# A change to a kernel

A Trainium2 kernel in raw Bass. Each change is traced through the code before it is run; then its result is given, and at the end why.

## The inputs

From the reference program:

~~~python
D_MODEL = 1024
BATCH = 1
SEQ = 1024
DEPTH = 1
N_HEADS = 8
HEAD_DIM = 64
ATTN_WIDTH = N_HEADS * HEAD_DIM
IDX_HEADS = 8
IDX_DIM = 64
INDEX_TOPK_MAX = 256
CONV_WIDTH = 512
CONV_GROUPS = 8
CONV_K = 3
N_BRANCHES = 2
D_FF = 2816
FFN_CONV_K = 3
Q_BLOCK = 64
EPS = 1e-6
kernel_name = "hybrid_gated_dsa_shortconv_convffn"
SPLIT_SIZES = (
    ATTN_WIDTH,
    ATTN_WIDTH,
    ATTN_WIDTH,
    IDX_HEADS * IDX_DIM,
    IDX_DIM,
    IDX_HEADS,
    CONV_WIDTH,
    CONV_WIDTH,
    CONV_WIDTH,
    N_BRANCHES * D_MODEL,
)
IN_COLS = sum(SPLIT_SIZES)
_drawn_inputs = setup_inputs
def setup_inputs(seed: int = 0) -> dict:
    key = jax.random.key(seed)
    ks = jax.random.split(key, 16)
    f32 = jnp.float32
    def nrm(k, shape, scale):
        return jax.random.normal(k, shape, f32) * scale
    return {
        "x": jax.random.normal(ks[0], (BATCH, SEQ, D_MODEL), f32),
        "norm_mix_g": 1.0 + nrm(ks[1], (DEPTH, D_MODEL), 0.02),
        "w_in": nrm(ks[2], (DEPTH, D_MODEL, IN_COLS), D_MODEL ** -0.5),
        "b_gate": nrm(ks[3], (DEPTH, N_BRANCHES * D_MODEL), 0.02),
        "w_attn_out": nrm(ks[4], (DEPTH, ATTN_WIDTH, D_MODEL), ATTN_WIDTH ** -0.5),
        "conv_w": nrm(ks[5], (DEPTH, CONV_K, CONV_WIDTH), CONV_K ** -0.5),
        "w_conv_out": nrm(ks[6], (DEPTH, CONV_WIDTH, D_MODEL), CONV_WIDTH ** -0.5),
        "w_o": nrm(ks[7], (DEPTH, D_MODEL, D_MODEL), D_MODEL ** -0.5),
        "norm_ffn_g": 1.0 + nrm(ks[8], (DEPTH, D_MODEL), 0.02),
        "w_up": nrm(ks[9], (DEPTH, D_MODEL, 2 * D_FF), D_MODEL ** -0.5),
        "ffn_conv_w": nrm(ks[10], (DEPTH, FFN_CONV_K, 2 * D_FF), FFN_CONV_K ** -0.5),
        "w_down": nrm(ks[11], (DEPTH, D_FF, D_MODEL), D_FF ** -0.5),
        "norm_final_g": 1.0 + nrm(ks[12], (D_MODEL,), 0.02),
    }
def setup_inputs(seed=0):
    import zlib
    import numpy as np
    out = dict(_drawn_inputs(seed))
    spreads = {}
    factors = {'b_gate': 8.0, 'norm_ffn_g': 4.434, 'norm_final_g': 2.894}
    for name, (base, spread) in spreads.items():
        noise = np.random.default_rng([zlib.crc32(name.encode()), seed]).standard_normal(out[name].shape)
        drawn = base * np.exp(spread * noise) if base else spread * noise
        out[name] = __import__('jax').numpy.asarray(drawn.astype(out[name].dtype))
    for name, factor in factors.items():
        out[name] = (out[name] * factor).astype(out[name].dtype)
    return out
~~~

## The kernel

This version passes the check below. Parts that the changes do not touch are left out, as marked.

~~~python
from contextlib import ExitStack, contextmanager
import numpy as np
import concourse.bass as bass
from concourse import mybir
P = 128
D = 1024
S = 1024
DT = D // P
ST = S // P
NH = 8
HD = 64
PT_ = NH * HD // P
# ... lines 13 to 18 left out
HALF = 512
# ... lines 20 to 22 left out
PAIRS = ST * PT_
C_IKW = 0
C_IQ = 1
C_CONV = 5
# ... lines 27 to 42 left out
MASKED = -1e30
def mask_at(t):
    return P * t * (t + 1) // 2
def wide(w):
    return w // PT_ >= 4
def s_names(w):
# ... lines 49 to 59 stand in the diff
    order += [("v", 0)]
    for p in range(1, PT_):
        order += [("v", p), ("vt", p - 1)]
    order += [("ga", 0), ("vt", PT_ - 1)] + [("ga", e) for e in range(1, DT)]
    order += s_names(0) + s_names(1)
    for w in range(PAIRS + 1):
        t, p = divmod(w, PT_)
        a, b = (pt_names(w) if w < PAIRS else []), (s_names(w + 2) if w + 2 < PAIRS else [])
# ... lines 68 to 75 stand in the diff
        order += [("up", g, m) for m in range(4)] + [("dn", g - 1, e) for e in range(DT)]
    order += [("dn", FT // 2 - 1, e) for e in range(DT)]
    order += ["n2_sum", "n2_bc"]
    return {name: n for n, name in enumerate(order)}
# ... lines 80 to 92 stand in the diff
def build(nc, xT, wts, consts, outT, bc_dram, ga_dram):
    f32, f32r = mybir.dt.float32, mybir.dt.float32r
    ALU, ACT = mybir.AluOpType, mybir.ActivationFunctionType
    ds = bass.ds
    U = tickets()
    PLACE = places(U)
    scale = float(HD) ** -0.5
    iw_scale = float(NH) ** -0.5 * float(HD) ** -0.5
    KB = 1024
    base = 16512
    X = base
    Q = X + 64 * KB
    M = Q + 80 * KB
    W = M + 18 * KB
    G = W + 28 * KB
    Z = G + 8 * KB
    def at(name, shape, dt, where):
        return nc.alloc_sbuf_tensor_at(name, [P, *shape], dt, offset=where)
    w_raw = at("w_raw", [3, 8, P], f32, W)
    w_hi = at("w_hi", [2, 8, P], f32r, W + 12 * KB)
    w_lo = at("w_lo", [2, 8, P], f32r, W + 20 * KB)
    stage = at("stage", [2, S], f32, G)
    const = at("const", [N_CONST], f32, Z)
    ident = at("ident", [P], f32, Z + 1024)
    ones = at("ones", [P], f32, Z + 1536)
    small = at("small", [64], f32, Z + 2048)
    iw_tok = at("iw_tok", [ST, NH], f32, Z + 2304)
    negmax = at("negmax", [4], f32, Z + 2560)
    sums = at("sums", [2, NH], f32, Z + 2592)
    top8 = at("top8", [8], f32, Z + 2656)
    recips = at("recips", [2, NH], f32, Z + 2688)
    nrm_acc = at("nrm_acc", [S], f32, Z + 3 * KB)
# ... lines 125 to 135 stand in the diff
    conv_h = at("conv_h", [CT, S], f32, Q)
    conv_c = at("conv_c", [CT, S], f32, Q + 16 * KB)
    conv_b = at("conv_b", [CT, S], f32, Q + 32 * KB)
    cv_hi = at("cv_hi", [CT, S], f32r, Q + 48 * KB)
    cv_lo = at("cv_lo", [CT, S], f32r, Q + 64 * KB)
    q_raw = at("q_raw", [PT_, S], f32, Q)
    k_hi = at("k_hi", [PT_, S], f32r, Q + 16 * KB)
# ... lines 143 to 150 left out
    rc_tok = at("rc_tok", [2, PT_, P], f32, X + 28 * KB)
    pt_hi = at("pt_hi", [2, ST, 2, P], f32r, X + 32 * KB)
    pt_lo = at("pt_lo", [2, ST, 2, P], f32r, X + 48 * KB)
    at_hi = at("at_hi", [PT_, S], f32r, X + 32 * KB)
# ... lines 155 to 167 left out
    with ctx:
        pair = [ctx.enter_context(nc.psum_tensor(f"pair{i}", [P, S], f32)) for i in range(4)]
        def sem(name):
            return ctx.enter_context(nc.semaphore(name))
        const_in = sem("const_in")
        x_loaded = [sem(f"x_loaded{d}") for d in range(DT)]
        w_loaded = [sem(f"w_loaded{s}") for s in range(3)]
        w_hi_done, w_lo_done = sem("w_hi_done"), sem("w_lo_done")
        out_ready = sem("out_ready")
# ... lines 177 to 185 stand in the diff
        iq_hi_done = sem("iq_hi_done")
        score_step, causal_done = sem("score_step"), sem("causal_done")
        topk_step, mask_done = sem("topk_step"), sem("mask_done")
        conv_step, conv_hi_done, conv_lo_done = sem("conv_step"), sem("conv_hi_done"), sem("conv_lo_done")
        gc_done, co_copied, bc_done = sem("gc_done"), sem("co_copied"), sem("bc_done")
        bc_stored = [sem("bc_stored0"), sem("bc_stored1")]
        ga_stored = [sem("ga_stored0"), sem("ga_stored1")]
        k_staged, k_lo_done, v_staged, v_lo_done = sem("k_staged"), sem("k_lo_done"), sem("v_staged"), sem("v_lo_done")
        qs_hi_done, qs_lo_done = sem("qs_hi_done"), sem("qs_lo_done")
        first_max_done = sem("first_max_done")
        exp_done, recip_done = sem("exp_done"), sem("recip_done")
        rc_widened, at_scaled = sem("rc_widened"), sem("at_scaled")
        pt_hi_done, at_hi_done, at_lo_done = sem("pt_hi_done"), sem("at_hi_done"), sem("at_lo_done")
        gate_loaded = [sem("gate_loaded0"), sem("gate_loaded1")]
        merged, mg_hi_done, mg_lo_done = sem("merged"), sem("mg_hi_done"), sem("mg_lo_done")
        first_up_copied, first_up_scaled = sem("first_up_copied"), sem("first_up_scaled")
        tap2_done, tap1_done, tap0_done = sem("tap2_done"), sem("tap1_done"), sem("tap0_done")
        silu_done, ff_done, u_hi_done, u_lo_done = sem("silu_done"), sem("ff_done"), sem("u_hi_done"), sem("u_lo_done")
        result_gained = sem("result_gained")
        result_scaled = {"dve": sem("result_scaled_dve"), "pool": sem("result_scaled_pool")}
        out_stored = [sem("out_stored0"), sem("out_stored1")]
        block = ctx.enter_context(nc.Block())
        def wait_output(eng, name, more=0):
            eng.wait_ge(out_ready, U[name] + 1 + more)
        def wait_evacuated(eng, name, laps=0):
# ... lines 211 to 216 stand in the diff
        def freed(name):
            return evacuated[PLACE[name][0]]
        def logits_of(w, a):
            n = (w // PT_ + 1) * P
            return (("s", w, a), slice(0, n)) if wide(w) else (("s", w), slice(a * HALF, a * HALF + n))
        def transposed(name):
# ... lines 223 to 227 left out
            both = psum(name)[:].rearrange("p (a k q) -> p a k q", a=2, q=P)
# ... lines 229 to 241 left out
        def _(sp):
            def load_chunk(c, lap=None):
                if c >= 3:
                    sp.wait_ge(w_lo_done, c - 2 + (0 if lap is None else 12 * lap))
                src = wts[c] if lap is None else wts[ds(c + 12 * lap, 1)].rearrange("a p n -> p (a n)")
                sp.dma_start(w_raw[:, c % 3].rearrange("p a b -> p (a b)"), src).then_inc(w_loaded[c % 3], 16)
            sp.dma_start(const[:], consts).then_inc(const_in, 16)
            for d in range(DT):
# ... lines 250 to 257 stand in the diff
                        sp.wait_ge(bc_done, e + 1)
                        sp.dma_start(bc_dram[e], conv_c[:, 2 + e % 2]).then_inc(bc_stored[e % 2], 16)
                e = c - (C_GA + 5)
                if 0 <= e < DT:
                    wait_evacuated(sp, ("ga", e))
                    sp.dma_start(ga_dram[e], stage[:, e % 2]).then_inc(ga_stored[e % 2], 16)
            wait_evacuated(sp, s_names(PAIRS - 1)[-1])
            for n in range(2):
                sp.wait_ge(bc_stored[n], 16 * DT // 2)
                sp.wait_ge(ga_stored[n], 16 * DT // 2)
            for e in range(DT):
                if e >= 2:
                    sp.wait_ge(merged, e - 1)
# ... lines 271 to 277 stand in the diff
                load_chunk(c)
            with sp.Fori(0, 5) as i:
                for n in range(12):
                    load_chunk(C_FF + 6 + n, i)
            for d in range(DT):
                who = "dve" if d in result_of["dve"] else "pool"
                sp.wait_ge(result_scaled[who], result_of[who].index(d) + 1)
                sp.dma_start(outT[d], result[:, d]).then_inc(out_stored[d % 2], 16)
            for n in range(2):
                sp.wait_ge(out_stored[n], 16 * DT // 2)
        @block.tensor
        def _(pe):
            def take_pair(name, more=0, laps=0):
                if PLACE[name][1] > 1:
                    pe.wait_ge(evacuated[PLACE[name][0]], PLACE[name][1] - 1 + laps)
            def three(out, w_h, w_l, x_h, x_l, first, last):
                nc.tensor.matmul(out, w_h, x_h, start=first, stop=False)
# ... lines 295 to 310 stand in the diff
                per = 8 // len(names)
                for n, name in enumerate(names):
                    take_pair(name, laps=laps_psum)
                    product(name, c % 2, range(n * per, (n + 1) * per), x_h, x_l, each_k, between)
            def norm_sum(n):
# ... lines 316 to 320 left out
                for t in range(ST):
                    last = nc.tensor.matmul(psum(name)[:, t:t + 1], nrm_acc[:, t * P:(t + 1) * P], ones[:, 0:1],
                                            start=True, stop=True)
                last.then_inc(out_ready, 1)
# ... lines 325 to 335 stand in the diff
            def first_two(n, k):
                name = ("ikw", ("iq", 0))[n]
                if k == 0:
                    pe.wait_ge(w_lo_done, n + 1)
                for half in range(2):
                    cols = slice(half * HALF, (half + 1) * HALF)
                    last = three(psum(name)[:, cols], w_hi[:, n, k], w_lo[:, n, k],
                                 xn_hi[:, k, cols], xn_lo[:, k, cols], k == 0, k == DT - 1)
                if k == DT - 1:
                    last.then_inc(out_ready, 1)
            for k in range(DT):
                pe.wait_ge(gained_lo, k + 1)
                first_two(0, k)
                if k:
# ... lines 350 to 384 stand in the diff
                chunk(C_GROUP + 3 * j + 2, [("co", 2 * j), ("co", 2 * j + 1)],
                      lambda k: cv_hi[:, k], lambda k: cv_lo[:, k],
                      each_k=(lambda k: pe.wait_ge(conv_lo_done, k + 1)) if j == 0 else None)
            for p in range(PT_):
                chunk(C_Q + p, [("q", p)], *from_xn())
            for p in range(PT_):
                chunk(C_K + p, [("k", p)], *from_xn())
            def v_transposes(p):
                take_pair(("vt", p))
                wait_evacuated(pe, ("v", p))
                for t in range(ST):
                    last = nc.tensor.transpose(psum(("vt", p))[:, t * P:(t + 1) * P],
                                               stage[:, 0, t * P:(t + 1) * P], ident[:])
                last.then_inc(out_ready, 1)
# ... lines 399 to 406 left out
            def logits(w, a):
# ... lines 408 to 414 left out
                for k0 in range(0, (t + 1) * P, HALF):
                    k1 = min(k0 + HALF, (t + 1) * P)
                    last = three(psum(name)[:, c.start + k0:c.start + k1],
# ... lines 418 to 421 left out
            def transpose_probs(w, a):
# ... lines 423 to 427 left out
                for kb in range(w // PT_ + 1):
                    last = nc.tensor.transpose(psum(name)[:, c0 + kb * P:c0 + (kb + 1) * P],
# ... lines 430 to 432 left out
            def probs_times_v(w):
# ... lines 434 to 437 left out
                for kb in range(t + 1):
                    last = three(psum(("o", w))[:, 0:2 * P], v_hi[:, kb, p * P:(p + 1) * P],
# ... lines 440 to 443 left out
            def reciprocals(t):
                name = ("sums", t)
                take_pair(name)
                pe.wait_ge(rc_widened, t + 1)
                for p in range(PT_):
                    last = nc.tensor.transpose(psum(name)[:, p * P:(p + 1) * P], rc_wide[:, t % 2, p], ident[:])
                last.then_inc(out_ready, 1)
# ... lines 451 to 455 left out
            for w in range(PAIRS + 1):
                if w < PAIRS and wide(w):
                    for a in range(2):
                        transpose_probs(w, a)
                        if w + 2 < PAIRS:
                            logits(w + 2, a)
                elif w < PAIRS:
                    for a in range(2):
                        transpose_probs(w, a)
                    for a in range(2):
# ... lines 466 to 473 stand in the diff
            for e in range(DT):
                chunk(C_WO + e, [("wo", e)], lambda k: mg_hi[:, k], lambda k: mg_lo[:, k],
                      each_k=(lambda k: pe.wait_ge(mg_lo_done, k + 1)) if e == 0 else None)
            def up(g, m, c, more=None, laps=0):
                chunk(c + m, [("up", g, m)], lambda k: xm_hi[:, k], xm_lo,
                      each_k=(lambda k: pe.wait_ge(gained_lo, DT + k + 1)) if g == 0 and m == 0 else None,
                      lap=more, laps_psum=laps)
            def down(g, c, more=None, laps=0):
                pe.wait_ge(u_lo_done, 2 * g + 2 + (0 if more is None else 4 * more))
# ... lines 483 to 500 left out
        def _(act):
            A = nc.scalar
# ... lines 503 to 529 left out
            wait_output(act, "ikw")
            act.wait_ge(acc_done, DT)
            A.copy(stage[0:HD + NH, 0], psum("ikw")[0:HD + NH]).then_inc(freed("ikw"), 1)
            after(C_IKW)
            wait_output(act, ("iq", 0))
            A.copy(stage[:, 1], psum(("iq", 0))[:]).then_inc(freed(("iq", 0)), 1)
            after(C_IQ)
            sqrt(0)
            spread(0)
            after(C_IQ + 1)
# ... lines 540 to 546 stand in the diff
            act.dma_start(ik_lo[HD:P].bitcast(f32), ik_lo[0:HD].bitcast(f32)).then_inc(ik_copied[1], 16)
            for p in range(1, PT_):
                if p >= 2:
# ... lines 550 to 576 stand in the diff
                if n in (8, 11):
                    conv_hi((n - 8) // 3)
            for j in range(4):
# ... lines 580 to 648 left out
            def exponentials(w, a):
# ... lines 650 to 658 left out
                A.activation(x, x, ACT.Exp, scale=-1.0, bias=negmax[:, k:k + 1],
                             accum_out=sums[:, t % 2, c:c + 1]).then_inc(exp_done, 1)
            def probs_hi(name):
# ... lines 662 to 665 left out
                A.copy(place(pt_hi), src).then_inc(pt_hi_done, 1)
            def outputs(w):
# ... lines 668 to 670 left out
                cols = slice(t * P, (t + 1) * P)
                A.copy(q_raw[0:HD, p, cols], psum(name)[0:HD, 0:P])
                A.copy(q_raw[HD:P, p, cols], psum(name)[HD:P, P:2 * P]).then_inc(freed(name), 1)
            def reciprocals(t):
                wait_output(act, ("sums", t))
                if t >= 2:
# ... lines 677 to 689 stand in the diff
                    if n < len(names):
                        probs_hi(names[n])
                    if w + 1 < PAIRS:
# ... lines 693 to 701 stand in the diff
                if e % 2:
                    after(C_AO + e // 2)
            def h_ready(e):
# ... lines 705 to 771 left out
        def _(pool):
            G_ = nc.gpsimd
            def lo(c, lap=None):
                pool.wait_ge(w_hi_done, c + 1 + (0 if lap is None else 12 * lap))
                G_.tensor_tensor(w_lo[:, c % 2], w_raw[:, c % 3], w_hi[:, c % 2].bitcast(f32),
                                 ALU.subtract).then_inc(w_lo_done, 1)
            G_.memset(ident[:], 0.0).then_inc(ident_zero, 1)
            G_.memset(ones[:], 1.0).then_inc(fixed_ready, 1)
            G_.memset(mask[:, 0:mask_at(2)], 0.0).then_inc(ident_zero, 1)
            pool.wait_ge(ident_zero, 2)
            G_.affine_select(out=ident[:], in_=ident[:], compare_op=ALU.not_equal, fill=1.0, base=0,
                             pattern=[[-1, P]], channel_multiplier=1).then_inc(fixed_ready, 1)
            for t in range(2):
                diag = mask[:, mask_at(t) + t * P:mask_at(t + 1)]
                last = G_.affine_select(out=diag, in_=diag, compare_op=ALU.is_ge, fill=MASKED, base=0,
                                        pattern=[[-1, P]], channel_multiplier=1)
# ... lines 788 to 808 stand in the diff
                        G_.tensor_tensor(cv_lo[:, p], conv_b[:, p], cv_hi[:, p].bitcast(f32),
                                         ALU.subtract).then_inc(conv_lo_done, 1)
            for j in range(4):
                lo(C_GROUP + 3 * j + 4)
                for n in range(2):
# ... lines 814 to 816 left out
                    G_.tensor_tensor(conv_c[:, 2 + n], conv_c[:, 2 + n], conv_c[:, n],
                                     ALU.mult).then_inc(bc_done, 1)
# ... lines 819 to 823 left out
            for p in range(PT_):
# ... lines 825 to 827 left out
                G_.tensor_tensor(k_lo[:, p], stage[:, p % 2], k_hi[:, p].bitcast(f32),
                                 ALU.subtract).then_inc(k_lo_done, 1)
            def v_lo_part(p):
                pool.wait_ge(v_staged, p + 1)
                wait_evacuated(pool, ("vt", p))
                G_.tensor_tensor(v_lo[:, :, p * P:(p + 1) * P],
                                 stage[:, 1].rearrange("p (t c) -> p t c", c=P),
                                 v_hi[:, :, p * P:(p + 1) * P].bitcast(f32), ALU.subtract).then_inc(v_lo_done, 1)
# ... lines 836 to 843 left out
            def widen(t):
                pool.wait_ge(recip_done, t + 1)
                if t >= 2:
# ... lines 847 to 863 stand in the diff
                pool.wait_ge(u_hi_done, n)
                G_.tensor_tensor(u_lo[:, (g + 1) % 2, a], ff_t[:, 2 * a + 1], u_hi[:, (g + 1) % 2, a].bitcast(f32),
                                 ALU.subtract).then_inc(u_lo_done, 1)
# ... lines 867 to 882 left out
        def _(dve):
            V = nc.vector
            steps = {}
            def step(s, ins):
                steps[s.name] = steps.get(s.name, 0) + 1
                ins.then_inc(s, 1)
                dve.wait_ge(s, steps[s.name])
            def accumulate(n, d):
# ... lines 891 to 893 left out
                if d == 0:
                    if n:
                        wait_output(dve, f"n{n - 1}_sum")
                    V.tensor_copy(nrm_acc[:], stage[:, 0]).then_inc(acc_done, 1)
                else:
                    V.tensor_tensor(nrm_acc[:], nrm_acc[:], stage[:, d % 2], ALU.add).then_inc(acc_done, 1)
            def norm_rms(n):
                v, s, y, t = small[:, 0:8], small[:, 8:16], small[:, 16:24], small[:, 24:32]
# ... lines 902 to 908 stand in the diff
                dve.wait_ge(sqrt_done, n + 1)
                step(newton, V.reciprocal(y, s))
                step(newton, V.tensor_tensor(t, y, y, ALU.mult))
                step(newton, V.tensor_tensor(t, t, v, ALU.mult))
                step(newton, V.tensor_scalar(t, t, -0.5, 1.5, ALU.mult, ALU.add))
                step(newton, V.tensor_tensor(y, y, t, ALU.mult))
                if n == 0:
# ... lines 916 to 924 stand in the diff
                                       ALU.mult, ALU.subtract).then_inc(gained_lo, 1)
            dve.wait_ge(const_in, 16)
            for d in range(DT):
                gained_low(0, d, x_in, T_GMIX, xn_lo[:, d], xn_hi)
                accumulate(0, d)
            norm_rms(0)
            wait_evacuated(dve, "n0_bc")
            wait_evacuated(dve, "ikw")
            x = stage[0:HD + NH, 0]
            V.tensor_tensor(x, x, rrms[0][0:HD + NH], ALU.mult).then_inc(idx_scaled, 1)
            wait_evacuated(dve, ("iq", 0))
            V.tensor_tensor(stage[:, 1], stage[:, 1], rrms[0][:], ALU.mult).then_inc(idx_scaled, 1)
            def scale_iq(p):
                wait_output(dve, ("iq", p))
                if p == 3:
                    dve.wait_ge(idx_lo_done, 3)
                V.tensor_tensor(iq_raw[:, p % 2], psum(("iq", p))[:], rrms[0][:], ALU.mult).then_inc(freed(("iq", p)), 1)
            def iq_low(p):
                dve.wait_ge(iq_hi_done, p + 1)
                if p:
# ... lines 945 to 951 stand in the diff
                                       ALU.mult, ALU.mult).then_inc(x_scaled, 1)
            scale_iq(1)
            dve.wait_ge(ik_hi_done, 1)
            V.tensor_tensor(ik_lo[0:HD], stage[0:HD, 0], ik_hi[0:HD].bitcast(f32),
                            ALU.subtract).then_inc(idx_lo_done, 1)
            dve.wait_ge(gained_lo, DT)
            iq_low(0)
# ... lines 959 to 972 stand in the diff
                wait_evacuated(dve, ("dots", t, hh))
                r = rel[:, hh % 2, 0:(t + 1) * P]
                w = iw_tok[:, t, hh:hh + 1]
                if hh == 0:
                    step(score_step, V.tensor_scalar(score, r, w, None, ALU.mult))
                else:
                    step(score_step, V.scalar_tensor_tensor(score, r, w, score, ALU.mult, ALU.add))
            done_rounds = [0]
            def topk_rounds(t, rounds):
                score = mask[:, mask_at(t):mask_at(t + 1)]
                first = 2 * done_rounds[0]
                dve.wait_ge(causal_done, t - 1)
                for r in range(rounds):
                    if first or r:
                        dve.wait_ge(topk_step, first + 2 * r)
                    V.max(top8[:], score).then_inc(topk_step, 1)
                    dve.wait_ge(topk_step, first + 2 * r + 1)
                    V.match_replace(score, top8[:], score, TAKEN).then_inc(topk_step, 1)
                done_rounds[0] += rounds
                dve.wait_ge(topk_step, 2 * done_rounds[0])
            def choose(t):
                score = mask[:, mask_at(t):mask_at(t + 1)]
                V.tensor_scalar(score, score, UNCHOSEN, MASKED, ALU.is_gt, ALU.mult).then_inc(mask_done, 1)
            def convolve(p):
                for n in range(3):
                    wait_evacuated(dve, ("conv", 3 * p + n))
# ... lines 999 to 1001 left out
                step(conv_step, V.tensor_tensor(u, u, y, ALU.mult))
                step(conv_step, V.tensor_scalar(y, u, tap(2), None, ALU.mult))
                step(conv_step, V.scalar_tensor_tensor(y[:, 1:S], u[:, 0:S - 1], tap(1), y[:, 1:S], ALU.mult, ALU.add))
# ... lines 1005 to 1026 stand in the diff
                choose(t)
            dve.wait_ge(mask_done, ST - 2)
            def q_split(t):
                dve.wait_ge(qs_hi_done, t + 1)
                V.tensor_tensor(qs_lo[:, t % 2], q_raw[:, :, t * P:(t + 1) * P], qs_hi[:, t % 2].bitcast(f32),
                                ALU.subtract).then_inc(qs_lo_done, 1)
            def masked_max(w, a):
                t = w // PT_
                n = (t + 1) * P
                name, cols = logits_of(w, a)
# ... lines 1037 to 1149 left out
def pack(w_in, w_attn_out, w_conv_out, w_o, w_up, w_down):
    def cols(w, c0):
        return w[:, c0:c0 + P].reshape(-1, P, P).transpose(1, 0, 2)
    ikw = np.zeros((D, P), w_in.dtype)
# ... lines 1154 to 1178 left out
def kernel(**inputs):
# ... lines 1180 to 1195 left out
    ins = [nc.dram_tensor(n, v.shape, f32, kind="ExternalInput").ap() for n, v in arrays.items()]
# ... lines 1197 to 1203 left out
~~~

## The check

Each version is built for the chip and then run in the instruction-level simulator with its race detector on. The run must end, and the outputs must be finite and agree with the reference within bounds. A version can fail by a data race, a semaphore race, a deadlock, NaN or inf, wrong values, a read of memory that it has not written, or a refusal by the build. The simulator fills memory that was never written with NaN and refuses most reads of bytes that still belong to an earlier tile.

## Change 1, to the kernel above

~~~diff
--- before.py
+++ after.py
@@ -49,11 +49,23 @@
     return [("s", w, 0), ("s", w, 1)] if wide(w) else [("s", w)]
 def pt_names(w):
     return [("pt", w, 0), ("pt", w, 1)] if wide(w) else [("pt", w)]
+DOTS = [(t, h) for t in range(2, ST) for h in range(NH)]
+DOTS_ALONE = 6
+DOTS_BEFORE = [[0, 0, 1, 1, 1, 1, 2, 2], [2, 2, 1, 1, 1, 1, 1, 1], *[[1] * DT] * 3]
+MIXED = len(DOTS_BEFORE)
+assert DOTS_ALONE + sum(map(sum, DOTS_BEFORE)) == len(DOTS)
+def dots_before(n, k=None):
+    if n >= MIXED:
+        return []
+    if k is None:
+        return [d for j in range(DT) for d in dots_before(n, j)]
+    first = DOTS_ALONE + sum(map(sum, DOTS_BEFORE[:n])) + sum(DOTS_BEFORE[n][:k])
+    return DOTS[first:first + DOTS_BEFORE[n][k]]
 def tickets():
-    order = ["ikw", ("iq", 0), "n0_sum", "n0_bc", ("iq", 1), ("iq", 2), ("iq", 3), "iw_tok"]
-    order += [("dots", t, h) for t in range(2, 4) for h in range(NH)]
+    order = ["ikw", ("iq", 0), "n0_sum", "n0_bc", ("iq", 1), ("iq", 2), "iw_tok", ("iq", 3)]
+    order += [("dots", *d) for d in DOTS[:DOTS_ALONE]]
     for n in range(3 * CT):
-        order += [("dots", 4 + n, h) for h in range(NH) if 4 + n < ST] + [("conv", n)]
+        order += [("dots", *d) for d in dots_before(n)] + [("conv", n)]
     for j in range(4):
         order += [("gc", 2 * j), ("gc", 2 * j + 1), ("co", 2 * j), ("co", 2 * j + 1)]
     order += [("q", p) for p in range(PT_)] + [("k", p) for p in range(PT_)]
@@ -68,8 +80,8 @@
         order += a[:1] + b[:1] + a[1:] + b[1:]
         if w >= 1:
             order += [("o", w - 1)]
-        if w >= 1 and p == 0:
-            order += [("sums", t - 1)]
+        if (w >= 1 and p == 0 and w < PAIRS) or w == PAIRS - 1:
+            order += [("sums", t if w == PAIRS - 1 else t - 1)]
     order += [("ao", e) for e in range(DT)] + [("wo", e) for e in range(DT)]
     order += [("up", 0, 0), "n1_sum", ("up", 0, 1), "n1_bc", ("up", 0, 2), ("up", 0, 3)]
     for g in range(1, FT // 2):
@@ -80,13 +92,13 @@
 def places(numbers):
     where, held, turn = {}, [0] * 4, 0
     for name in numbers:
-        mixed = name[0] in ("dots", "conv") and (4 <= name[1] if name[0] == "dots" else name[1] < ST - 4)
-        if mixed:
-            pair = name[1] % 2 if name[0] == "conv" else 2 + name[2] % 2
+        if name[0] == "conv" and name[1] < MIXED:
+            pair = name[1] % 2
+            turn = 1 - pair
+        elif name[0] == "dots" and name[1:] not in DOTS[:DOTS_ALONE]:
+            pair = 2 + name[2] % 2
         else:
             pair, turn = turn, (turn + 1) % 4
-        if name == ("dots", 4, 0):
-            turn = 0
         held[pair] += 1
         where[name] = (pair, held[pair])
     return where
@@ -125,11 +137,11 @@
     xn_hi = at("xn_hi", [DT, S], f32r, X)
     xn_lo = at("xn_lo", [DT, S], f32r, X + 32 * KB)
     x_in = at("x_in", [DT, S], f32, Q)
-    nrm_diag = [at("nrm_diag0", [ST, P], f32, M + 2 * KB), at("nrm_diag1", [ST, P], f32, Q + 60 * KB)]
+    nrm_wide = [at("nrm_wide0", [ST, P], f32, M + 2 * KB), at("nrm_wide1", [ST, P], f32, Q + 60 * KB)]
     rrms = [at("rrms0", [S], f32, M + 6 * KB), at("rrms1", [S], f32, Q + 56 * KB)]
     iq_raw = at("iq_raw", [2, S], f32, M + 10 * KB)
-    iq_hi = at("iq_hi", [PT_, S], f32r, Q + 48 * KB)
-    iq_lo = at("iq_lo", [PT_, S], f32r, Q + 64 * KB)
+    iq_both = at("iq_both", [NH, S], f32r, Q + 48 * KB)
+    iq_lo = at("iq_lo", [2, S], f32r, Q + 32 * KB)
     ik_hi = at("ik_hi", [S], f32r, Q + 40 * KB)
     ik_lo = at("ik_lo", [S], f32r, Q + 44 * KB)
     rel = at("rel", [2, S], f32, G)
@@ -177,9 +189,11 @@
         evacuated = [sem(f"evacuated{i}") for i in range(4)]
         fixed_ready, ident_zero = sem("fixed_ready"), sem("ident_zero")
         square_done, acc_done, newton = sem("square_done"), sem("acc_done"), sem("newton")
-        var_done, sqrt_done, diag_done = sem("var_done"), sem("sqrt_done"), sem("diag_done")
+        var_done, sqrt_done, wide_done = sem("var_done"), sem("sqrt_done"), sem("wide_done")
         gained_hi, gained_lo = sem("gained_hi"), sem("gained_lo")
-        x_scaled, xn_hi_done, xn_lo_done = sem("x_scaled"), sem("xn_hi_done"), sem("xn_lo_done")
+        x_scaled, xn_hi_done = sem("x_scaled"), sem("xn_hi_done")
+        xn_lo_done = {"dve": sem("xn_lo_done_dve"), "pool": sem("xn_lo_done_pool")}
+        iq_moved = [[sem(f"iq{p}_{what}_moved") for what in ("odd_hi", "odd_lo", "even_lo")] for p in range(PT_)]
         idx_scaled, idx_lo_done = sem("idx_scaled"), sem("idx_lo_done")
         ik_hi_done = sem("ik_hi_done")
         ik_copied = [sem("ik_hi_copied"), sem("ik_lo_copied")]
@@ -211,6 +225,7 @@
             eng.wait_ge(evacuated[PLACE[name][0]], PLACE[name][1] + laps)
         def xm_lo(k):
             return xm_lo_parts[k // 4][:, k % 4]
+        xn_lo_of = {"dve": [1, 3, 6], "pool": [0, 2, 4, 5, 7]}
         result_of = {"dve": [0, 1, 3, 4, 6, 7], "pool": [2, 5]}
         def psum(name):
             return pair[PLACE[name][0]]
@@ -250,8 +265,19 @@
                 if d < 2:
                     load_chunk(d)
                 sp.dma_start(x_in[:, d], xT[d]).then_inc(x_loaded[d], 16)
+            def move_queries(p):
+                even, odd, low = iq_both[:, 2 * p].bitcast(f32), iq_both[:, 2 * p + 1].bitcast(f32), iq_lo[:, p % 2].bitcast(f32)
+                sp.wait_ge(iq_hi_done, p + 1)
+                sp.dma_start(odd[0:HD], even[HD:P]).then_inc(iq_moved[p][0], 16)
+                sp.wait_ge(idx_lo_done, p + 2)
+                sp.dma_start(odd[HD:P], low[HD:P]).then_inc(iq_moved[p][1], 16)
+                sp.wait_ge(iq_moved[p][0], 16)
+                sp.dma_start(even[HD:P], low[0:HD]).then_inc(iq_moved[p][2], 16)
             for c in range(2, C_AO + 5):
                 load_chunk(c)
+                if c in (6, 7, 8):
+                    for p in {6: (0, 1), 7: (2,), 8: (3,)}[c]:
+                        move_queries(p)
                 j, at_end = divmod(c - (C_GROUP + 2 + 5), 3)
                 if at_end == 0 and 0 <= j < 4:
                     for e in (2 * j, 2 * j + 1):
@@ -271,7 +297,7 @@
                 sp.dma_start(gate_in[:, e % 2, 0], ga_dram[e]).then_inc(gate_loaded[e % 2], 16)
                 sp.dma_start(gate_in[:, e % 2, 1], bc_dram[e]).then_inc(gate_loaded[e % 2], 16)
                 if e == 1:
-                    sp.wait_ge(at_scaled, ST)
+                    sp.wait_ge(at_scaled, ST - 1 + PT_)
                     for d in range(DT):
                         sp.dma_start(h[:, d], xT[d]).then_inc(x_loaded[d], 16)
             for c in range(C_AO + 5, C_FF + 6):
@@ -295,16 +321,23 @@
                 nc.tensor.matmul(out, w_h, x_l, start=False, stop=False)
                 return nc.tensor.matmul(out, w_l, x_h, start=False, stop=last)
             def product(name, slot, blocks, x_h, x_l, each_k=None, between=None):
-                assert between is None or len(blocks) == DT
-                for half in range(2):
-                    cols = slice(half * HALF, (half + 1) * HALF)
+                both = [slice(0, HALF), slice(HALF, S)]
+                def step(n, b, cols):
+                    return three(psum(name)[:, cols], w_hi[:, slot, b], w_lo[:, slot, b],
+                                 x_h(n)[:, cols], x_l(n)[:, cols], n == 0, n == len(blocks) - 1)
+                if between is None:
+                    for cols in both:
+                        for n, b in enumerate(blocks):
+                            if each_k is not None and cols == both[0]:
+                                each_k(n)
+                            last = step(n, b, cols)
+                else:
                     for n, b in enumerate(blocks):
-                        if each_k is not None and half == 0:
+                        between(n)
+                        if each_k is not None:
                             each_k(n)
-                        last = three(psum(name)[:, cols], w_hi[:, slot, b], w_lo[:, slot, b],
-                                     x_h(n)[:, cols], x_l(n)[:, cols], n == 0, n == len(blocks) - 1)
-                        if between is not None and n % 2 == 0:
-                            between(4 * half + n // 2)
+                        for cols in both:
+                            last = step(n, b, cols)
                 last.then_inc(out_ready, 1)
             def chunk(c, names, x_h, x_l, each_k=None, lap=None, laps_psum=0, between=None):
                 pe.wait_ge(w_lo_done, c + 1 + (0 if lap is None else 12 * lap))
@@ -325,11 +358,9 @@
             def norm_spread(n):
                 name = f"n{n}_bc"
                 take_pair(name)
-                pe.wait_ge(diag_done, n + 1)
-                for half in range(2):
-                    last = nc.tensor.matmul(psum(name)[:, half * HALF:(half + 1) * HALF], ones[:],
-                                            nrm_diag[min(n, 1)][:, 4 * half:4 * half + 4].rearrange("p a b -> p (a b)"),
-                                            start=True, stop=True)
+                pe.wait_ge(wide_done, n + 1)
+                for t in range(ST):
+                    last = nc.tensor.transpose(psum(name)[:, t * P:(t + 1) * P], nrm_wide[min(n, 1)][:, t], ident[:])
                 last.then_inc(out_ready, 1)
             def from_xn():
                 return (lambda k: xn_hi[:, k]), (lambda k: xn_lo[:, k])
@@ -350,35 +381,40 @@
                     first_two(1, k - 1)
             first_two(1, DT - 1)
             norm_sum(0)
-            chunk(C_IQ + 1, [("iq", 1)], *from_xn(), between=lambda n: norm_spread(0) if n == 4 else None)
-            for p in range(2, PT_):
-                chunk(C_IQ + p, [("iq", p)], *from_xn())
+            def xn_ready(k):
+                who = "dve" if k in xn_lo_of["dve"] else "pool"
+                pe.wait_ge(xn_lo_done[who], xn_lo_of[who].index(k) + 1)
+            chunk(C_IQ + 1, [("iq", 1)], *from_xn(), between=lambda n: norm_spread(0) if n == 5 else None)
+            chunk(C_IQ + 2, [("iq", 2)], *from_xn())
             take_pair("iw_tok")
             pe.wait_ge(idx_scaled, 1)
             for t in range(ST):
                 last = nc.tensor.transpose(psum("iw_tok")[:, t * NH:(t + 1) * NH],
                                            stage[HD:HD + NH, 0, t * P:(t + 1) * P], ident[HD:HD + NH, HD:HD + NH])
             last.then_inc(out_ready, 1)
+            chunk(C_IQ + 3, [("iq", 3)], *from_xn())
             for s in ik_copied:
                 pe.wait_ge(s, 16)
             def dots(t, hh):
                 name = ("dots", t, hh)
-                p, r = hh // 2, slice(HD * (hh % 2), HD * (hh % 2) + HD)
+                p = hh // 2
                 take_pair(name)
-                pe.wait_ge(idx_lo_done, p + 2)
+                for s in iq_moved[p]:
+                    pe.wait_ge(s, 16)
                 for k0 in range(0, (t + 1) * P, HALF):
                     cols = slice(k0, min(k0 + HALF, (t + 1) * P))
-                    q = slice(t * P, (t + 1) * P)
-                    last = three(psum(name)[:, cols], iq_hi[r, p, q], iq_lo[r, p, q],
-                                 ik_hi[r, cols], ik_lo[r, cols], True, True)
+                    q = iq_both[:, hh, t * P:(t + 1) * P]
+                    nc.tensor.matmul(psum(name)[:, cols], q, ik_hi[:, cols], start=True, stop=False)
+                    last = nc.tensor.matmul(psum(name)[:, cols], q, ik_lo[:, cols], start=False, stop=True)
                 last.then_inc(out_ready, 1)
-            for t in range(2, 4):
-                for hh in range(NH):
-                    dots(t, hh)
+            for d in DOTS[:DOTS_ALONE]:
+                dots(*d)
             for n in range(3 * CT):
+                def between(k):
+                    for d in dots_before(n, k):
+                        dots(*d)
                 chunk(C_CONV + n, [("conv", n)], *from_xn(),
-                      each_k=(lambda k: pe.wait_ge(xn_lo_done, k + 1)) if n == 0 else None,
-                      between=(lambda hh: dots(4 + n, hh)) if 4 + n < ST else None)
+                      each_k=xn_ready if n == 0 else None, between=between if n < MIXED else None)
             for j in range(4):
                 chunk(C_GROUP + 3 * j, [("gc", 2 * j)], *from_xn())
                 chunk(C_GROUP + 3 * j + 1, [("gc", 2 * j + 1)], *from_xn())
@@ -466,8 +502,10 @@
                         logits(w + 2, a)
                 if w >= 1:
                     probs_times_v(w - 1)
-                if w >= 1 and w % PT_ == 0:
+                if w >= 1 and w % PT_ == 0 and w < PAIRS:
                     reciprocals(w // PT_ - 1)
+                if w == PAIRS - 1:
+                    reciprocals(ST - 1)
             for j in range(4):
                 chunk(C_AO + j, [("ao", 2 * j), ("ao", 2 * j + 1)], lambda k: at_hi[:, k], lambda k: at_lo[:, k],
                       each_k=(lambda k: pe.wait_ge(at_lo_done, k + 1)) if j == 0 else None)
@@ -540,7 +578,7 @@
             act.wait_ge(idx_scaled, 1)
             A.copy(ik_hi[0:HD], stage[0:HD, 0]).then_inc(ik_hi_done, 1)
             act.wait_ge(idx_scaled, 2)
-            A.copy(iq_hi[:, 0], stage[:, 1]).then_inc(iq_hi_done, 1)
+            A.copy(iq_both[:, 0], stage[:, 1]).then_inc(iq_hi_done, 1)
             act.wait_ge(ik_hi_done, 1)
             act.dma_start(ik_hi[HD:P].bitcast(f32), ik_hi[0:HD].bitcast(f32)).then_inc(ik_copied[0], 16)
             act.wait_ge(idx_lo_done, 1)
@@ -550,27 +588,26 @@
                     wait_output(act, ("iq", p))
                     after(C_IQ + p)
                 wait_evacuated(act, ("iq", p))
-                A.copy(iq_hi[:, p], iq_raw[:, p % 2]).then_inc(iq_hi_done, 1)
+                A.copy(iq_both[:, 2 * p], iq_raw[:, p % 2]).then_inc(iq_hi_done, 1)
             def relu(t, hh):
                 name, n, number = ("dots", t, hh), (t + 1) * P, NH * (t - 2) + hh
                 wait_output(act, name)
                 if number >= 2:
                     act.wait_ge(score_step, number - 1)
                 A.activation(rel[:, hh % 2, 0:n], psum(name)[:, 0:n], ACT.Relu).then_inc(freed(name), 1)
-            for t in range(2, 4):
-                for hh in range(NH):
-                    relu(t, hh)
-                    if t == 2:
-                        act.wait_ge(x_scaled, hh + 1)
-                        A.copy(xn_hi[:, hh], x_in[:, hh]).then_inc(xn_hi_done, 1)
+            wait_output(act, ("iq", PT_ - 1))
+            for d in range(DT):
+                act.wait_ge(x_scaled, d + 1)
+                A.copy(xn_hi[:, d], x_in[:, d]).then_inc(xn_hi_done, 1)
+                if 1 <= d <= DOTS_ALONE:
+                    relu(*DOTS[d - 1])
             def conv_hi(p):
                 act.wait_ge(conv_step, 5 * (p + 1))
                 A.copy(cv_hi[:, p], conv_b[:, p]).then_inc(conv_hi_done, 1)
             for n in range(3 * CT):
                 p, which = divmod(n, 3)
-                if 4 + n < ST:
-                    for hh in range(NH):
-                        relu(4 + n, hh)
+                for d in dots_before(n):
+                    relu(*d)
                 wait_output(act, ("conv", n))
                 A.copy((conv_h, conv_c, conv_b)[which][:, p], psum(("conv", n))[:]).then_inc(freed(("conv", n)), 1)
                 after(C_CONV + n)
@@ -677,13 +714,20 @@
                     act.wait_ge(at_scaled, t - 1)
                 A.copy(rc_tok[:, t % 2].rearrange("p a b -> p (a b)"),
                        psum(("sums", t))[:, 0:PT_ * P]).then_inc(freed(("sums", t)), 1)
+            def attention_hi(p):
+                act.wait_ge(at_scaled, ST + p)
+                A.copy(at_hi[:, p], q_raw[:, p]).then_inc(at_hi_done, 1)
             q_split(0)
             exponentials(0, 0)
             exponentials(0, 1)
             for w in range(PAIRS + 2):
                 if w >= 2:
                     outputs(w - 2)
-                if w >= PT_ and w % PT_ == 1:
+                if w == PAIRS:
+                    reciprocals(ST - 1)
+                    attention_hi(0)
+                    attention_hi(1)
+                if PT_ <= w < PAIRS and w % PT_ == 1:
                     reciprocals(w // PT_ - 1)
                 names = pt_names(w) if w < PAIRS else []
                 for n in range(2):
@@ -693,9 +737,8 @@
                         exponentials(w + 1, n)
                 if w % PT_ == 0 and w // PT_ + 1 < ST:
                     q_split(w // PT_ + 1)
-            act.wait_ge(at_scaled, ST)
-            for p in range(PT_):
-                A.copy(at_hi[:, p], q_raw[:, p]).then_inc(at_hi_done, 1)
+            attention_hi(2)
+            attention_hi(3)
             for e in range(DT):
                 act.wait_ge(merged, e + 1)
                 A.copy(mg_hi[:, e], stage[:, e % 2]).then_inc(mg_hi_done, 1)
@@ -788,21 +831,19 @@
             last.then_inc(fixed_ready, 1)
             for c in range(C_CONV + 2):
                 lo(c)
-            for d in range(DT):
+            for d in xn_lo_of["pool"]:
                 pool.wait_ge(xn_hi_done, d + 1)
                 G_.tensor_tensor(xn_lo[:, d], x_in[:, d], xn_hi[:, d].bitcast(f32),
-                                 ALU.subtract).then_inc(xn_lo_done, 1)
+                                 ALU.subtract).then_inc(xn_lo_done["pool"], 1)
             def causal(t):
                 pool.wait_ge(score_step, NH * (t - 1))
                 diag = mask[:, mask_at(t) + t * P:mask_at(t + 1)]
                 G_.affine_select(out=diag, in_=diag, compare_op=ALU.is_ge, fill=ACAUSAL, base=0,
                                  pattern=[[-1, P]], channel_multiplier=1).then_inc(causal_done, 1)
-            causal(2)
-            causal(3)
             for c in range(C_CONV + 2, C_GROUP + 4):
                 lo(c)
-                if c < C_CONV + 6:
-                    causal(c - C_CONV + 2)
+                if C_CONV + 2 <= c < C_CONV + ST:
+                    causal(c - C_CONV)
                 if c in (C_CONV + 10, C_CONV + 13, C_GROUP + 2):
                     for p in {C_CONV + 10: (0,), C_CONV + 13: (1,), C_GROUP + 2: (2, 3)}[c]:
                         pool.wait_ge(conv_hi_done, p + 1)
@@ -847,17 +888,18 @@
                     wait_output(pool, ("sums", t - 2))
                 G_.tensor_copy(rc_wide[:, t % 2].rearrange("p a (b c) -> p (a b) c", c=HD),
                                recips[:, t % 2].unsqueeze(2).to_broadcast([P, NH, HD])).then_inc(rc_widened, 1)
-            def scale_outputs(t):
+            def scale_outputs(t, pairs=slice(0, PT_)):
                 wait_evacuated(pool, ("sums", t))
-                for p in range(PT_):
+                for p in range(pairs.start, pairs.stop):
                     wait_evacuated(pool, ("o", PT_ * t + p))
-                x = q_raw[:, :, t * P:(t + 1) * P]
-                G_.tensor_tensor(x, x, rc_tok[:, t % 2], ALU.mult).then_inc(at_scaled, 1)
+                x = q_raw[:, pairs, t * P:(t + 1) * P]
+                G_.tensor_tensor(x, x, rc_tok[:, t % 2, pairs], ALU.mult).then_inc(at_scaled, 1)
             for t in range(ST):
                 widen(t)
                 if t:
                     scale_outputs(t - 1)
-            scale_outputs(ST - 1)
+            for p in range(PT_):
+                scale_outputs(ST - 1, slice(p, p + 1))
             for c in range(C_AO + 2, C_FF + 6):
                 lo(c)
             def u_lo_part(g, a, n):
@@ -902,7 +944,7 @@
                 a = f"n{n}_sum"
                 wait_output(dve, a)
                 if n:
-                    dve.wait_ge(diag_done, n)
+                    dve.wait_ge(wide_done, n)
                 V.tensor_scalar(v, psum(a)[:, 0:ST], 1.0 / D, EPS, ALU.mult, ALU.add).then_inc(freed(a), 1)
                 wait_evacuated(dve, a)
                 V.tensor_copy(t, v).then_inc(var_done, 1)
@@ -916,9 +958,7 @@
                     dve.wait_ge(fixed_ready, 3)
                 else:
                     wait_output(dve, f"n{n - 1}_bc")
-                for t in range(ST):
-                    last = V.tensor_scalar(nrm_diag[min(n, 1)][:, t], ident[:], y[:, t:t + 1], None, ALU.mult)
-                last.then_inc(diag_done, 1)
+                V.tensor_copy(nrm_wide[min(n, 1)][:], y.unsqueeze(2).to_broadcast([P, ST, P])).then_inc(wide_done, 1)
             def gained_low(n, d, src, g0, lo_part, hi):
                 dve.wait_ge(gained_hi, DT * n + d + 1)
                 V.scalar_tensor_tensor(lo_part, src[:, d], const[:, g0 + d:g0 + d + 1], hi[:, d].bitcast(f32),
@@ -945,7 +985,11 @@
                     wait_evacuated(dve, ("iq", p))
                 else:
                     dve.wait_ge(idx_scaled, 2)
-                V.tensor_tensor(iq_lo[:, p], iq_raw[:, p % 2] if p else stage[:, 1], iq_hi[:, p].bitcast(f32),
+                if p >= 2:
+                    for s in iq_moved[p - 2][1:]:
+                        dve.wait_ge(s, 16)
+                hi = iq_both[:, 2 * p].bitcast(f32)
+                V.tensor_tensor(iq_lo[:, p % 2], iq_raw[:, p % 2] if p else stage[:, 1], hi,
                                 ALU.subtract).then_inc(idx_lo_done, 1)
             def scale_x(d):
                 V.scalar_tensor_tensor(x_in[:, d], x_in[:, d], const[:, T_GMIX + d:T_GMIX + d + 1], rrms[0][:],
@@ -959,14 +1003,15 @@
             iq_low(1)
             for d in range(4):
                 scale_x(d)
-            for p in (2, 3):
-                scale_iq(p)
-                iq_low(p)
-                for d in (2 * p, 2 * p + 1):
-                    scale_x(d)
+            scale_iq(2)
+            iq_low(2)
+            for d in range(4, DT):
+                scale_x(d)
             wait_output(dve, "iw_tok")
             V.tensor_scalar(iw_tok[:].rearrange("p t h -> p (t h)"), psum("iw_tok")[:, 0:ST * NH], iw_scale, None,
                             ALU.mult).then_inc(freed("iw_tok"), 1)
+            scale_iq(3)
+            iq_low(3)
             wait_evacuated(dve, "iw_tok")
             def add_score(t, hh):
                 score = mask[:, mask_at(t):mask_at(t + 1)]
@@ -1005,22 +1050,25 @@
                 step(conv_step, V.scalar_tensor_tensor(y[:, 2:S], u[:, 0:S - 2], tap(0), y[:, 2:S], ALU.mult, ALU.add))
                 step(conv_step, V.tensor_tensor(b, b, y, ALU.mult))
             ROUNDS = TOPK // 8
-            for t in range(2, 4):
-                for hh in range(NH):
-                    add_score(t, hh)
-            for t in range(4, ST):
-                for hh in range(NH):
-                    add_score(t, hh)
-                    topk_rounds(2, ROUNDS // (NH * (ST - 4)))
+            for d in range(DT):
+                if d in xn_lo_of["dve"]:
+                    dve.wait_ge(xn_hi_done, d + 1)
+                    V.tensor_tensor(xn_lo[:, d], x_in[:, d], xn_hi[:, d].bitcast(f32),
+                                    ALU.subtract).then_inc(xn_lo_done["dve"], 1)
+                if 1 <= d <= DOTS_ALONE:
+                    add_score(*DOTS[d - 1])
+            for t, hh in DOTS[DOTS_ALONE:]:
+                add_score(t, hh)
+                topk_rounds(2, {4: 1, 5: 2, 6: 1}.get(t, 0))
             choose(2)
             convolve(0)
             topk_rounds(3, ROUNDS)
             choose(3)
             convolve(1)
-            topk_rounds(4, 20)
+            topk_rounds(4, 8)
             convolve(2)
             convolve(3)
-            topk_rounds(4, ROUNDS - 20)
+            topk_rounds(4, ROUNDS - 8)
             choose(4)
             for t in range(5, ST):
                 topk_rounds(t, ROUNDS)
~~~

### Trace

1. The hunks, in the diff's order.
 - `tickets`: adds `DOTS`, `DOTS_ALONE = 6` and `DOTS_BEFORE`, and moves `iw_tok` before `("iq", 3)`. The last `sums` ticket moves to `w == PAIRS - 1`.
 - `places`: a new rule for the PSUM pair of each `conv` and `dots`.
 - Buffers: `nrm_diag` becomes `nrm_wide`. `iq_both` (32 KB) takes Q+48..Q+80 KB, and `iq_lo` (8 KB) takes Q+32..Q+40 KB.
 - Semaphores: `wide_done`, a split `xn_lo_done`, and twelve `iq_moved`.
 - SP: `move_queries`, and `at_scaled` waited at `ST - 1 + PT_`.
 - PE: `product` with `between` runs k outermost; `norm_spread` uses transposes; `dots` contracts over 128 rows; dots are spread through `conv` 0 to 4; `reciprocals(7)` comes earlier.
 - ACT: `iq_both` copies, interleaved `xn_hi` copies and relus, `attention_hi`.
 - Pool: five of the `xn_lo` parts, `causal` moved into the `lo` loop, `scale_outputs` per pair at the end.
 - DVE: broadcast copy, `iq_low` waits, new score order, `topk_rounds` after every dot from the seventh on.

2. Counts. The rows of `DOTS_BEFORE` sum to 8, 10, 8, 8, 8 = 42, and 42 + 6 = 48 = 6 · 8, so the assertion holds. Top-k rounds for t = 2: 8·1 + 8·2 + 8·1 = 32. For t = 4: 8 + (ROUNDS − 8). With a top-k of 256, ROUNDS is 32 and both agree.

3. Are the PSUM places in PE order? The cycle gives `ikw` 0, `iq0` 1, `n0_sum` 2, `n0_bc` 3, `iq1` 0, `iq2` 1, `iw_tok` 2, `iq3` 3. The lone dots take 0, 1, 2, 3, 0, 1. Dots (2,6) and (2,7) take 2 and 3, and `conv` 0 takes pair 0 as its fifth holder. `take_pair` waits for the previous holder each time. The out_ready tickets match: the dots inside `conv` n finish before its last matmul. Closed.

4. Does the interleaved `product` break accumulation? The two halves are 512 fp32 each, so they are different banks, and each has its own start at n == 0. Dots go to pairs 2 and 3 while `conv` 0 to 4 hold pair 0 or 1. The Trainium skill, on PSUM, limits a first-matmul clear to its own bank. Closed.

5. `nrm_wide[:, t]` holds y[token, t] in every column, and its transpose puts y[token] in every row, as ones times the diagonal did. `ident` is complete because `dve.wait_ge(fixed_ready, 3)` precedes `wide_done`. The new copy reads `y` after a `step` has waited for it. Closed.

6. Query layout. ACT writes `iq_both[:, 2p]` = [even hi; odd hi]. SP copies the odd hi to `odd[0:HD]` after `iq_hi_done` p+1, then the odd lo to `odd[HD:P]` after `idx_lo_done` p+2. The even lo goes over `even[HD:P]` last. Can that overwrite a row still being read? `sp.wait_ge(iq_moved[p][0], 16)` covers the DMA reader, and `idx_lo_done` p+2 covers DVE's read of `hi`. With `ik_hi` and `ik_lo` duplicated in both halves, (hi+lo)·k_hi + (hi+lo)·k_lo is right. Each DMA has its own semaphore, reaching 16 once.

7. Reuse of `iq_lo[:, p % 2]`: for p = 2 and 3 DVE waits `iq_moved[p - 2][1:]`, the two DMAs that read it. SP issues the moves of p = 0 and 1 after chunk 6's load. That load needs only `w_lo_done` 4, and `iq` 1 needs only chunk 2. No cycle there. `conv_b[0]` at Q+32 KB is written after `conv` 2, by when dot (2,6) has waited on all the p = 3 moves.

8. `xn_hi` is rewritten after `wait_output(act, ("iq", PT_ - 1))`, so PE has finished with the old values. `xn_lo` writes follow `xn_hi_done`. In DVE's first loop d = 1 scores dot 0 and d = 6 scores dot 5. ACT's relu 2 at d = 3 needs score_step 1, which DVE gives at d = 1. ACT's copy at d = 3 comes before that relu, so DVE's wait for `xn_hi_done` 4 is met. `score_step` reaches 6.

9. DVE's next loop, first trip: `for t, hh in DOTS[DOTS_ALONE:]`. `DOTS` starts with the eight heads of t = 2, so index 6 is (2, 6).
 - `add_score(2, 6)` brings `score_step` to 7. PE issues this dot inside `conv` 0 before k = 2, and ACT's `relu(2, 6)` waits for score_step 5. Both go through.
 - Then `topk_rounds(2, {4: 1, 5: 2, 6: 1}.get(2, 0))` runs with rounds = 0. Does zero rounds mean no instruction? In the body, `dve.wait_ge(causal_done, t - 1)` stands before `for r in range(rounds)` and under no condition. With t = 2 it waits for `causal_done` ≥ 1.

10. Who raises `causal_done`? Only `causal(t)`, which starts with `pool.wait_ge(score_step, NH * (t - 1))`. For t = 2 that is `score_step` ≥ 8. The eighth increment is `add_score(2, 7)`, next on DVE, behind the wait of step 9. `step(score_step, …)` in `add_score` is the only printed source of `score_step`. The cycle is DVE (score_step 7, waiting causal_done 1) and Pool (waiting score_step 8).

11. Could an early `causal` save it? The diff removes `causal(2)` and `causal(3)` from before the loop. The first is now at c = C_CONV + 2 = 7, behind `lo(7)`, and waits for the same 8 wherever it stands. The affine_selects for t = 0 and 1 raise `fixed_ready`, not `causal_done`. The old code called `topk_rounds(2, …)` only after `add_score(4, 0)` and later, with `score_step` at least 17, so the same wait was harmless. With the printed semaphores nothing breaks the cycle.

12. What stalls after it? ACT's `relu(2, 7)` needs score_step 6 and passes; `relu(3, 0)`, number 8, needs score_step 7 and passes. `relu(3, 1)`, number 9, needs score_step 8 and blocks. ACT cannot reach the copy of `conv` 0, so `after(C_CONV)` never comes and the later weights and the output stores stay unissued.

13. Remaining places, briefly. `at_scaled` ends at 7 + 4 = 11 = `ST - 1 + PT_`, and `attention_hi(p)` waits for 8 + p, which is pair p of the last block. `at_hi[0]` and `at_hi[1]` cover X+32..X+40 KB, the first slot of `pt_hi`; the slot chosen by w is in lines left out. This code lies beyond the stall. The moved causal calls give t = 2..7 at c = 7..12, six calls as before.

14. Weighing. The certain fault on every schedule is the unconditional `causal_done` wait in the zero-round call after dot (2, 6), met before any output is stored. The layout, move and PSUM changes before it closed in steps 3 to 8, so no earlier race or wrong value is expected. The forecast is a deadlock between DVE and Pool.

Verdict before the run: it deadlocks (chance of passing: 3 in 100).

### Result

The version deadlocked.

~~~text
DeadlockException: Deadlock detected!
simulate(): machine quiescent with 7 timeline(s) still parked — deadlock:
  Core 0: DVE waits for PL, PL waits for ACT, ACT waits for DVE.
  The program has branches, so an instruction said to be still to come may never run.
  Core 0: DVE is stuck at I-8220 (EventSemaphore, just before kernel.py:1024): causal_done (Sem152) is 0 and must be >= 1. PL I-7732 (TensorScalarAffineSelect, kernel.py:841) would add 1, but comes 2 instructions after I-7730, where PL is stuck; 5 more instructions would add to it.
  Core 0: PL is stuck at I-7730 (TensorTensor, kernel.py:819): w_hi_done (Sem112) is 7 and must be >= 8. ACT I-6493 (TensorCopy, kernel.py:545) would add 1, but comes 11 instructions after I-6476, where ACT is stuck; 71 more instructions would add to it.
  Core 0: ACT is stuck at I-6476 (Activation, kernel.py:597): score_step (Sem151) is 7 and must be >= 8. DVE I-8221 (TensorScalarPtr, kernel.py:1024) would add 1, but comes 1 instruction after I-8220, where DVE is stuck; 40 more instructions would add to it.
  Core 0: PE is stuck at I-871 (EventSemaphore, just before kernel.py:407): evacuated3 (Sem118) is 4 and must be >= 5. ACT I-6476 (Activation, kernel.py:597) would add 1, but ACT is stuck at it; 79 more instructions would add to it.
  Core 0: SP is stuck at I-162 (DMACopy, kernel.py:262): w_lo_done (Sem113) is 7 and must be >= 8. PL I-7730 (TensorTensor, kernel.py:819) would add 1, but PL is stuck at it; 71 more instructions would add to it.
~~~

## Trying a fix

Steps 9 and 10 found it: DVE's I-8220 is the zero-round wait for `causal_done` 1 after dot (2, 6), with `score_step` at 7. PL is held earlier than step 10 says, at `w_hi_done` 8. A repair must make no call when no rounds are due.

~~~diff
--- before.py
+++ after.py
@@ -1060,5 +1060,6 @@
             for t, hh in DOTS[DOTS_ALONE:]:
                 add_score(t, hh)
-                topk_rounds(2, {4: 1, 5: 2, 6: 1}.get(t, 0))
+                if 4 <= t < 7:
+                    topk_rounds(2, {4: 1, 5: 2, 6: 1}[t])
             choose(2)
             convolve(0)
~~~

DVE now scores dots (2, 6) to (3, 7) without a causal wait, so ACT can copy `conv` 0 and Pool likely gets `w_hi_done` 8 before (4, 0) needs `causal(2)`. The later causal calls need scores 16 to 48, all from dots in `conv` 1 to 4, before the weight parts behind them are needed. The rounds still total 32. The remaining risk is a fault in the untested tail, such as the earlier `attention_hi`; it looks ordered. Chance of passing: 87 in 100.

The patched version passed the check.

The pass confirms that skipping the empty calls cures the fault: DVE reaches (2, 7) and the rounds stay 32. It adds no order and gives up no part of the change. The cause's "must make no call" is too strong, since a return at the head of `topk_rounds` for zero rounds would do too. The forecast's "likely" rested on the left-out `after`. The patched version was not run on a chip, and no other printed call has zero rounds.

## Why change 1 failed

The rule comes from the code: a zero-trip loop does not remove the wait ahead of it. Before the change, the first call of `topk_rounds(2, …)` came after `add_score(4, 0)`, at `score_step` 17, past all that `causal(2)` needs. On a chip the same semaphore waits would never be met; the Trainium skill's page on debugging hangs names unsatisfiable waits as a cause of hangs.

The trace in hindsight. The forecast of a deadlock was right. Step 9 decided it, with step 10's arithmetic on `score_step`. Step 10 is false in "The cycle is DVE (score_step 7, waiting causal_done 1) and Pool (waiting score_step 8)": Pool stopped earlier, in `lo(7)`, and ACT is the third member. Step 14 repeats it in "a deadlock between DVE and Pool". Step 11 had placed `causal` behind `lo(7)`, and step 12 had ACT's stop at `relu(3, 1)` right; the two were not joined into the cycle. The link from `after(C_CONV)` to the weights of chunk 7 rests on left-out lines. The patched version settles the doubts on the query moves, the pair order and the earlier `attention_hi` for the simulator only.

To carry over. When a helper is called with a count that may be zero, list the waits it makes outside its loop, and check for every such call that each increment can come without anything later on the waiting engine.
